# A change to a kernel

A Trainium2 kernel in Tile for eight cores. Each change is traced through the code before it is run; then its result is given, and at the end why.

## The inputs

From the reference program:

~~~python
D_MODEL = 1024
BATCH = 1
SEQ = 1024
DEPTH = 1
A_GROUPS = 4
A_GROUP_CH = 128
A_CHUNK = 128
A_WIDTH = A_GROUPS * A_GROUP_CH
B_HEADS = 4
B_HEAD_DIM = 128
B_CONV = 4
B_CHUNK = 64
B_WIDTH = B_HEADS * B_HEAD_DIM
C_PATTERNS = ((128, 1), (512, 4), (2048, 16))
C_GROUPS = 3
C_HEADS = 4
C_HEAD_DIM = 128
C_BLOCK = 128
C_WIDTH = C_HEADS * C_HEAD_DIM
C_QK_W = C_GROUPS * C_WIDTH
REL_BUCKETS = 32
REL_MAX_DIST = 2048
N_BRANCH = 3
BRANCH_W = 512
N_IN = 2 * A_WIDTH + 4 * B_WIDTH + 2 * B_HEADS + 2 * C_QK_W + C_WIDTH + N_BRANCH * D_MODEL
MOE_GROUPS = 4
MOE_EXPERTS_PER_GROUP = 8
MOE_EXPERTS = MOE_GROUPS * MOE_EXPERTS_PER_GROUP
MOE_TOPK = 2
MOE_FF = 512
MOE_BLOCK = 128
EPS = 1e-6
kernel_name = 'hybrid_gated_parallel_mixers_hier_moe'
~~~

## The kernel

This version passes the check below. Parts that the changes do not touch are left out, as marked.

~~~python
import math
import ml_dtypes
import numpy as np
import concourse.bass as bass
from concourse import mybir
F = mybir.dt.float32
BF = mybir.dt.bfloat16
H = mybir.dt.float16
FR = mybir.dt.float32r
A = mybir.ActivationFunctionType
OP = mybir.AluOpType
AX = mybir.AxisListType
RG = [list(range(8))]
NEG = -30000.0
BIG = 1.0e30
def input_shard_spec():
    r8 = ("core_a", "core_b", "hbm")
    return {
        "w1": (None, r8, None, None),
        "w3": (None, r8, None, None),
        "w2": (None, r8, None, None),
    }
def _bucket(dist):
    n = np.maximum(dist, 0)
    large = 16 + (np.log(np.maximum(n, 1) / 16) / math.log(2048 / 16) * 16).astype(np.int32)
    large = np.minimum(large, 31)
    return np.where(n < 16, n, large).astype(np.int32)
# ... lines 28 to 49 left out
def _consts():
    i = np.arange(128)
    same = (i[:, None] // 64) == (i[None, :] // 64)
    ident = np.eye(128)
# ... lines 54 to 59 left out
    rows = [
# ... lines 61 to 63 left out
        np.tile(i[None, :] + 1, (128, 1)),
# ... lines 65 to 73 left out
NCON = 11
RB0 = 60 * 1024
RC0 = RB0 + 76 * 1024
NBYTES = {F: 4, BF: 2, H: 2, FR: 4, mybir.dt.int32: 4}
class Region:
    def __init__(self, pool, base):
        self.pool, self.top, self.tags = pool, base, {}
    def reserve(self, key, size, bufs=1):
        self.tags[key] = [self.top, size, bufs, 0]
        self.top += size * bufs
    def tile(self, shape, dt, name=None, tag=None, bufs=1, size=None):
        n = NBYTES[dt]
        for d in shape[1:]:
            n *= d
        key = tag or name
        if key not in self.tags:
            slot = (max(n, size or 0) + 63) // 64 * 64
            self.tags[key] = [self.top, slot, bufs, 0]
            self.top += slot * bufs
        ent = self.tags[key]
        base, slot, bufs, cnt = ent
        assert n <= slot, (name, n, slot)
        ent[3] += 1
        return self.pool.tile(shape, dt, name=name, tag="%s_%d" % (key, cnt), offset=base + cnt % bufs * slot)
NC0 = 4
(C_ID, C_TRI, C_ONE, C_IOTA) = range(4)
(C_U, C_SAME, C_MT, C_MP, C_ST, C_BD, C_LEQ) = range(7)
def kernel(tc, ins, outs):
    nc = tc.nc
    V, S, G, T, Y = nc.vector, nc.scalar, nc.gpsimd, nc.tensor, nc.sync
# ... lines 104 to 130 left out
    scr = nc.dram_tensor("bias_scr", [4, 128, 640], BF)
    def mm(o, l, r, start=True, stop=True, chk=False):
        return T.matmul(o, l, r, start=start, stop=stop, skip_group_check=chk)
    def rsqrt_col(dst, src, eps):
        G.tensor_scalar(dst, src, eps, None, OP.add)
        n = dst.shape[0]
        G.tensor_tensor(dst, dst, neghalf[:n, 0:1].to_broadcast(list(dst.shape)), OP.pow)
    from contextlib import ExitStack
    with ExitStack() as es:
        p0 = es.enter_context(tc.sbuf_pool(name="p0", bufs=1))
        ps = [es.enter_context(tc.psum_pool(name="ps", bufs=1))]
        def pj(shape=(128, 512), dt=F, name="pj"):
            return ps[0].tile(list(shape), dt, tag="pj", bufs=3, name=name)
        def sm(shape=(128, 512), dt=F, name="sm"):
            return ps[0].tile(list(shape), dt, tag="sm", bufs=3, name=name)
        def ga(shape=(128, 512), dt=F, name="ga"):
            return ps[0].tile(list(shape), dt, tag="ga", bufs=2, name=name)
        pm_ = es.enter_context(tc.sbuf_pool(name="pm", bufs=1))
        pA = Region(pm_, 0)
        hc = pA.tile([128, 8, 1024], H, tag="hc", name="hc")
        p1 = Region(pm_, RB0)
        pc = Region(pm_, RC0)
# ... lines 153 to 157 left out
        xB = [p1.tile([128, 1024], BF, name="xB%d" % n, tag="s%d" % n) for n in range(4)]
        for n in range(4):
            Y.dma_start(out=xB[n][:], in_=x[bass.ds(pp * 512 + n * 128, 128), :])
        identb = p0.tile([128, 128], BF, name="identb")
        S.dma_start(out=identb[:], in_=idb_d[:])
        xh = p1.tile([16, 1024], BF, tag="sa2", name="xh")
        S.dma_start(out=xh[:], in_=x[bass.ds(spid % 2 * 496, 16), :])
        con = p0.tile([128, NC0, 128], F, name="con")
        Y.dma_start(out=con[:, 0, :], in_=con_d[:][:, 0, :])
        gm = p0.tile([128, 8], BF, name="gm")
        Y.dma_start(out=gm[:], in_=ins["norm_mix_g"][0].rearrange("(k p) -> p k", p=128))
        per = p0.tile([128, 4], F, name="per")
        Y.dma_start(out=per[:], in_=per_d[:][bass.ds(pid, 1)].rearrange("o a b -> (o a) b"))
        cnm = p1.tile([128, NCON - NC0, 128], F, name="cnm")
        wB = p1.tile([128, 4, 8, 128], BF, tag="wB", name="wB")
        wBv = w_in[:, 1024:3072].rearrange("(k p) (j h c) -> p j k h c", p=128, j=4, h=4)
        wba8 = p1.tile([128, 8, 8], BF, name="wba8")
        def load_wB(j):
            Y.dma_start(
                out=wB[:, j], in_=wBv[:, j, :, bass.ds(hh, 1), :].rearrange("p k o c -> p k (o c)")
            )
# ... lines 179 to 181 left out
        cwb = p1.tile([128, 3, 4], BF, name="cwb")
        cwv = ins["b_conv_w"][0].rearrange("q (j h c) -> c j h q", j=3, h=4)
        def load_cw(j):
            Y.dma_start(out=cwb[:, j, :], in_=cwv[:, j, bass.ds(hh, 1), :].rearrange("c o q -> c (o q)"))
# ... lines 186 to 188 left out
        load_cw(2)
        Y.dma_start(out=cnm[:], in_=con_d[:][:, NC0:NCON, :])
        sc8 = p0.tile([128, 2, 4], BF, name="sc8")
        Y.dma_start(out=sc8[:, 0, :], in_=ins["b_a_log"][0:1, :].to_broadcast([128, 4]))
        Y.dma_start(out=sc8[:, 1, :], in_=ins["b_dt_bias"][0:1, :].to_broadcast([128, 4]))
        load_wB(3)
        Y.dma_start(out=con[:, 1:NC0, :], in_=con_d[:][:, 1:NC0, :])
        ngb = p0.tile([128, 1], BF, name="ngb")
        Y.dma_start(out=ngb[:], in_=ins["b_norm_g"][0].rearrange("(p o) -> p o", o=1))
        wCa = pA.tile([128, 4, 8, 128], BF, tag="wst", bufs=4, name="wCa")
        wCb = pA.tile([128, 4, 8, 128], BF, tag="wst", bufs=4, name="wCb")
        wvu = [pA.tile([128, 8, 512], BF, tag="wst", bufs=4, name="wvu%d" % q) for q in range(2)]
        wC = [wCa[:, j] for j in range(4)] + [wCb[:, j] for j in range(3)]
        wCq = w_in[:, 3080:6152].rearrange("(k p) (g h c) -> p g k h c", p=128, g=6, h=4)
        wCv = w_in[:, 6152:6664].rearrange("(k p) (h c) -> p k h c", p=128, h=4)
        for q, c0 in enumerate((512, 0)):
            lastw = Y.dma_start(out=wvu[q][:], in_=w_in[:, c0:c0 + 512].rearrange("(k p) c -> p k c", p=128))
        def load_wC():
          nonlocal lastw
          grd0 = p0.tile([1, 16], H, name="grd0")
          with tc.issue_after(lastw.ins):
            lastw = Y.dma_start(out=grd0[:], in_=ohn[0:1, 0, 0:16])
          with tc.issue_after(lastw.ins):
           for j in range(6):
            Y.dma_start(out=wC[j], in_=wCq[:, j, :, bass.ds(hh, 1), :].rearrange("p k o c -> p k (o c)"))
           Y.dma_start(out=wC[6], in_=wCv[:, :, bass.ds(hh, 1), :].rearrange("p k o c -> p k (o c)"))
        yd = [nc.dram_tensor("yd%d" % q, [1152, 512], BF) for q in range(2)]
        hd = nc.dram_tensor("h2_all", [1024, 1024], BF)
        rbb = pc.tile([32, 12], BF, name="rbb")
        Y.dma_start(out=rbb[:], in_=ins["rel_bias"][:, :])
        btab = pc.tile([33, 4, 640], BF, tag="lg", bufs=2, name="btab", size=5632)
        Y.dma_start(out=btab[:].rearrange("p a c -> p (a c)"), in_=bt_d[:][bass.ds(pp, 1)].rearrange("o a b -> (o a) b"))
        neghalf = p0.tile([128, 1], F, name="neghalf")
        V.memset(neghalf[:], -0.5)
        epst = p0.tile([128, 1], F, name="epst")
        V.memset(epst[:], 4e-6)
        ident = con[:, C_ID, :]
        gmf = p0.tile([128, 8], F, name="gmf")
        V.tensor_copy(gmf[:], gm[:])
        onesf = p0.tile([128, 128], F, name="onesf")
        G.memset(onesf[:], 1.0)
        onesr = p0.tile([128, 128], FR, name="onesr")
# ... lines 231 to 233 left out
        hi = p1.tile([128, 8, 528], BF, tag="hi", name="hi")
        lo = p1.tile([128, 8, 528], BF, tag="lo", name="lo")
        ss5 = p0.tile([128, 5], F, name="ss5")
        V.memset(ss5[:], 1.0)
        jnk = [p1.tile([128, 1024], BF, name="jnk%d" % q, tag="sq", bufs=2) for q in range(2)]
        pxt = [t(shape=(128, 2, 512), dt=BF, name="pxt") for t in (pj, pj, pj, sm)]
        def stat(n):
            if n % 2:
                V.tensor_tensor_reduce(
                    out=jnk[1][:], in0=xB[n][:], in1=xB[n][:], scale=1.0 / 1024, scalar=0.0,
                    op0=OP.mult, op1=OP.add, accum_out=ss5[:, n:n + 1],
                )
            else:
                S.activation(jnk[0][:], xB[n][:], A.Square, scale=1.0 / 32, accum_out=ss5[:, n:n + 1])
# ... lines 248 to 265 left out
        rs5 = p0.tile([128, 5], F, name="rs5")
        G.tensor_tensor(rs5[:], ss5[:], neghalf[:, 0:1].to_broadcast([128, 5]), OP.pow)
        ssh = p0.tile([16, 1], F, name="ssh")
# ... lines 269 to 272 left out
        rsb = p1.tile([128, 528], F, name="rsb")
# ... lines 274 to 277 left out
        ohi = pc.tile([128, 8, 128], BF, name="ohi")
        olo = pc.tile([128, 8, 128], BF, name="olo")
        ohn = pc.tile([128, 8, 128], H, name="ohn")
# ... lines 281 to 286 left out
        phs = p1.tile([128, 8, 16], F, tag="xh", name="phs")
# ... lines 288 to 290 left out
        rso = p0.tile([128, 2], F, name="rso")
# ... lines 292 to 301 left out
        cw = p1.tile([128, 3, 4], F, name="cw")
        with tc.issue_after(anc.ins):
            V.tensor_copy(cw[:, 0:2], cwb[:, 0:2])
        wba = p1.tile([128, 8, 2], BF, name="wba")
# ... lines 306 to 310 left out
        ab = p0.tile([128, 2], F, name="ab")
# ... lines 312 to 314 left out
        silu2 = p1.tile([128, 3, 512], F, name="silu2")
        zs = p1.tile([128, 512], F, name="zs")
        def b_proj(js, ps_):
            prs_ = [ps_(name="pr") for j in js]
            for k in range(8):
                for j, pr in zip(js, prs_):
                    mm(pr[:], wB[:, j, k, :], hi[:, k, 16:528], k == 0, False)
                    mm(pr[:], wB[:, j, k, :], lo[:, k, 16:528], False, k == 7)
            return prs_
        def b_conv(j, pr):
# ... lines 325 to 328 left out
            raw = p1.tile([128, 528], F, tag="raw", bufs=2, name="raw")
# ... lines 330 to 335 left out
            acc = p1.tile([128, 512], F, tag="acc", bufs=2, name="acc")
# ... lines 337 to 341 left out
            th = p1.tile([128, 512], F, tag="th", bufs=2, name="th")
# ... lines 343 to 353 left out
        pbs = p1.tile([128, 4, 2], F, name="pbs")
        V.tensor_tensor(pbs[:], pba[:], rs5[:, 0:4].unsqueeze(2).to_broadcast([128, 4, 2]), OP.mult)
        sp = p1.tile([128, 4], F, name="sp")
        S.activation(sp[:], pbs[:, :, 1], A.Softplus, bias=ab[:, 1:2])
        ea = p1.tile([128, 1], F, name="ea")
        S.activation(ea[:], ab[:, 0:1], A.Exp)
        gg = p1.tile([128, 4], F, name="gg")
        V.tensor_scalar(gg[:], sp[:], ea[:], -1.0, OP.mult, OP.mult)
        be = p1.tile([128, 4], F, name="be")
# ... lines 363 to 367 left out
        for j in (1, 0):
            sq = p1.tile([128, 512], FR, tag="sq", bufs=2, name="sq")
# ... lines 370 to 372 left out
            rts[j] = p1.tile([128, 512], F, tag="rt", bufs=2, name="rt")
# ... lines 374 to 380 left out
        def blk(ap, n):
            return ap[:, n * 128:(n + 1) * 128]
# ... lines 383 to 385 left out
        gc = p1.tile([128, 4], F, name="gc")
        V.tensor_copy(gc[:], pgc[:, 0, :])
        ed = p1.tile([128, 4], F, name="ed")
        V.tensor_tensor(ed[:], pgc[:, 1, :], gc[:], OP.subtract)
        S.activation(ed[:], ed[:], A.Exp)
        egc = p1.tile([128, 4], F, name="egc")
# ... lines 392 to 395 left out
        DT = p1.tile([128, 512], F, tag="raw", bufs=2, name="DT")
        DN = p1.tile([128, 512], F, tag="raw", bufs=2, name="DN")
# ... lines 398 to 402 left out
        qd = p1.tile([128, 512], F, tag="sa2", name="qd")
# ... lines 404 to 408 left out
        egl = p1.tile([128, 8], F, name="egl")
# ... lines 410 to 413 left out
        bm = p1.tile([128, 512], F, tag="th", bufs=2, name="bm")
# ... lines 415 to 423 left out
        L = p1.tile([128, 512], F, tag="s0", name="L")
        for n in range(4):
            lastL = V.scalar_tensor_tensor(blk(L, n), blk(pkk, n), be[:, n:n + 1], blk(DN, n), OP.mult, OP.mult)
        LT = p1.tile([128, 512], F, tag="s1", name="LT")
# ... lines 428 to 432 left out
        at = p1.tile([128, 512], F, tag="th", bufs=2, name="at")
        V.scalar_tensor_tensor(at[:], pkq[:], 128.0 ** -0.5, DT[:], OP.mult, OP.mult)
        def v4(ap):
            return ap.rearrange("p (n c) -> p n c", n=4)
        bdb = cnm[:, C_BD:C_BD + 1, :].to_broadcast([128, 4, 128])
        id4 = con[:, C_ID:C_ID + 1, :].to_broadcast([128, 4, 128])
        X = p1.tile([128, 512], H, tag="s2", name="X")
        XT = p1.tile([128, 512], H, tag="s3", name="XT")
        V.tensor_tensor(v4(X[:]), v4(L[:]), bdb, OP.mult)
        V.tensor_tensor(v4(XT[:]), v4(LT[:]), bdb, OP.mult)
        NN = p1.tile([128, 512], H, name="NN")
        G.tensor_tensor(NN[:], L[:], X[:], OP.subtract)
        R = p1.tile([128, 512], H, tag="acc", bufs=2, name="R")
        V.tensor_tensor(v4(R[:]), id4, v4(XT[:]), OP.subtract)
        def sqmm(l, r, name):
            p = sm(name=name)
            for n in range(4):
                mm(blk(p, n), blk(l, n), blk(r, n))
            return p
        def h16(tag, name):
            return p1.tile([128, 512], H, tag=tag, bufs=2, name=name)
        Xp, XTp = X, XT
        for rnd in range(3):
# ... lines 456 to 463 left out
            Rn = p1.tile([128, 512], H, tag="acc", bufs=2, name="Rn")
            V.tensor_tensor(Rn[:], R[:], prr[:], OP.add)
            R = Rn
# ... lines 467 to 470 left out
        QT = h16("XTn", "QT")
        S.activation(QT[:], pq1[:], A.Copy)
        pq0 = sqmm(R, NN, "pq0")
        Q = h16("Xn", "Q")
# ... lines 475 to 478 left out
        ZT = h16("Xn", "ZT")
# ... lines 480 to 487 left out
        th = p1.tile([128, 512], F, tag="sq", bufs=2, name="thz")
# ... lines 489 to 492 left out
        ng = p1.tile([128, 1], F, name="ng")
# ... lines 494 to 501 left out
        big1 = p1.tile([128, 2, 4, 256], F, tag="hi", name="big1")
        big2 = p1.tile([128, 2, 4, 256], F, tag="lo", name="big2")
        big3 = p1.tile([128, 2, 8, 128], F, tag="wB", name="big3")
# ... lines 505 to 507 left out
        bh = p1.tile([128, 4], F, name="bh")
        V.tensor_scalar(bh[:], be[:], 0.5, None, OP.mult)
        bg = p1.tile([128, 4], F, name="bg")
        V.tensor_tensor(bg[:], be[:], egc[:], OP.mult)
        for n in range(4):
            S.activation(rhs[:, n, 0:128], blk(pvt, n), A.Copy, scale=bh[:, n:n + 1])
            S.activation(rhs[:, n, 128:256], blk(pkt, n), A.Copy, scale=bg[:, n:n + 1])
            for c in range(2):
                V.tensor_scalar(kd[:, 2 * n + c, :], blk(pkt, n), ed[:, n:n + 1], per[:, 2 + c:3 + c], OP.mult, OP.mult)
        def pairs(lhs, rhs_, out_):
            for half in range(2):
                py = sm((128, 2, 256), name="py")
                for q in range(2):
                    n = half * 2 + q
                    mm(py[:, q, :], blk(lhs, n), rhs_[:, n, :])
                out_(slice(half * 2, half * 2 + 2), py)
        rh16 = p1.tile([128, 4, 256], H, tag="rt", bufs=2, name="rh16")
        yy16 = p1.tile([128, 4, 256], H, tag="rt", bufs=2, name="yy16")
        V.tensor_copy(rh16[:, 0:2], rhs[:, 0:2])
        G.tensor_copy(rh16[:, 2:4], rhs[:, 2:4])
        def to16(hs, py):
            (S.activation(yy16[:, hs, :], py[:], A.Copy) if hs.start else V.tensor_copy(yy16[:, hs, :], py[:]))
        def first(hs, py):
            V.tensor_copy(ya_[:, hs, :], py[:])
            G.tensor_tensor(y0[:, hs, :], rhs[:, hs, :], ya_[:, hs, :], OP.subtract)
        def resid(hs, py):
            V.tensor_tensor(rh16[:, hs, :], y0[:, hs, :], py[:], OP.subtract)
        def correct(hs, py):
            V.tensor_tensor(ya_[:, hs, :], ya_[:, hs, :], py[:], OP.add)
# ... lines 537 to 553 left out
        st = p1.tile([128, 9, 128], F, tag="silu2", name="st")
        gp = p1.tile([128, 8, 128], F, tag="hi", name="gp")
        gq = p1.tile([128, 512], F, tag="raw", bufs=2, name="gq")
# ... lines 557 to 573 left out
        for c in range(1, 8):
            mm(pgq[:, c * 64:(c + 1) * 64], gp[:, c, :], qd[:, c * 64:(c + 1) * 64])
        S.activation(gq[:, 64:512], pgq[:, 64:512], A.Copy)
        po = sm(name="po")
        for n in range(4):
            mm(blk(po, n), ya_[:, n, 0:128], blk(at, n), n == 0, False)
        for c in range(1, 8):
            mm(po[:, c * 64:(c + 1) * 64], st[:, c, :], qd[:, c * 64:(c + 1) * 64], False, False)
        stsc = V.tensor_scalar(
            st[:, 0, :], sall[:, bass.ds(vh * 2, 1), :].rearrange("p o f -> p (o f)"), s1c, None, OP.mult
        )
        pomm = mm(po[:], st[:, 0, :], gq[:], False, True)
        osb = p1.tile([128, 512], F, tag="acc", bufs=2, name="osb")
        S.activation(osb[:], po[:], A.Copy)
        sq = p1.tile([128, 512], FR, tag="sq", bufs=2, name="sqo")
        V.tensor_tensor(sq[:], osb[:], osb[:], OP.mult)
# ... lines 590 to 592 left out
        rt = p1.tile([128, 512], F, tag="raw", bufs=2, name="rto")
        eps6 = p0.tile([128, 1], F, name="eps6")
        V.memset(eps6[:], 1e-6)
        S.activation(rt[:], pn[:], A.Ln, scale=1.0 / 128, bias=eps6[:])
        S.activation(rt[:], rt[:], A.Exp, scale=-0.5)
        V.tensor_tensor(osb[:], osb[:], rt[:], OP.mult)
        ysnd = p1.tile([128, 4, 2, 256], H, tag="wB", name="ysnd")
        for s_ in range(2):
            S.activation(ysnd[:, :, s_, 0:128], v4(osb[:]), A.Copy)
            V.tensor_tensor(ysnd[:, :, s_, 128:256], v4(osb[:]), ysnd[:, :, s_, 0:128], OP.subtract)
        yrb = p0.tile([128, 8, 256], H, name="yrb")
        with tc.collective(replica_groups=RG, shared_outs=[yrb[:]], sems=1) as cc:
            (rv,) = cc.sems
            inc = cc.remote_dma_broadcast_einops(
                yrb[:], ysnd[:].rearrange("p h s f -> p (h s) f"), remote_sem=rv, rearrange="R p S f -> S p R f"
            )
            cc.wait_inc(rv, inc, acquire=[yrb[:]])
        lng = pc.tile([128, 2, 512], BF, name="lng")
        Y.dma_start(out=lng[:, 0, :], in_=ins["a_ln_g"][0:1, :].to_broadcast([128, 512]))
        Y.dma_start(out=lng[:, 1, :], in_=ins["a_ln_b"][0:1, :].to_broadcast([128, 512]))
        wsb = pc.tile([128, 4, 128], BF, name="wsb")
        Y.dma_start(out=wsb[:], in_=ins["a_w_s"][0].rearrange("g t s -> t g s"))
        bsb = pc.tile([128, 4], BF, name="bsb")
        Y.dma_start(out=bsb[:], in_=ins["a_b_s"][0].rearrange("g t -> t g"))
        hcv = hc[:].rearrange("p (h s) (k i q) -> p s h k i q", s=2, k=8, q=2)
        tq = tpid % 2
        def toks(k, other, s0=0, s1=2, h0=0, h1=4):
            q_ = (1 - tq) if other else tq
            return hcv[:, s0:s1, h0:h1, k, :, bass.ds(q_, 1)].rearrange("p s h i o -> p s h (i o)")
        rbf = pc.tile([33, 3], BF, name="rbf")
        V.memset(rbf[:], 1.0)
        with tc.issue_after(lastL.ins):
          V.tensor_copy(
            rbf[:32, :], rbb[:].rearrange("b (g h) -> b g h", g=3)[:, :, bass.ds(vh, 1)].rearrange("b g o -> b (g o)")
        )
        brow = pc.tile([128, 4, 640], BF, tag="lg", bufs=2, name="brow")
        for a, g in ((0, 0), (1, 0), (2, 1), (3, 2)):
            for c0, c1 in ((0, 512), (512, 640)):
                pb_ = ga((128, c1 - c0), name="pb_")
                mm(pb_[:], rbf[:, g:g + 1].to_broadcast([33, 128]), btab[:, a, c0:c1])
                S.activation(brow[:, a, c0:c1], pb_[:], A.Copy)
        S.dma_start(out=scr[:, :, :].rearrange("a p c -> p a c"), in_=brow[:])
        bias = pc.tile([128, 1408], BF, name="bias")
# ... lines 636 to 638 left out
        qTc = pc.tile([128, 3, 512], BF, name="qTc")
        kTc = pc.tile([128, 2048], BF, name="kTc")
        kofs = (0, 1024, 1536)
        for g in range(3):
            pq = pj(name="pq")
            for k in range(8):
                mm(pq[:], wC[g][:, k, :], toks(k, 0), k == 0, k == 7)
            S.activation(qTc[:, g, :], pq[:], A.Copy, scale=128.0 ** -0.5)
            for half in range(2 if g == 0 else 1):
                pk2 = pj(name="pk2")
                for k in range(8):
                    mm(pk2[:], wC[3 + g][:, k, :], toks(k, half), k == 0, k == 7)
                S.activation(kTc[:, kofs[g] + half * 512:kofs[g] + (half + 1) * 512], pk2[:], A.Copy)
        vt = pc.tile([128, 8, 128], BF, name="vt")
        vT = pc.tile([128, 2, 512], BF, name="vT")
        for o_ in range(2):
            pv = pj(name="pv")
            for k in range(8):
                mm(pv[:], wC[6][:, k, :], toks(k, o_), k == 0, k == 7)
            S.activation(vT[:, o_, :], pv[:], A.Copy)
        pvt8 = pj((128, 8, 128), BF, name="pvt8")
        for n in range(8):
            T.transpose(pvt8[:, n, :], vT[:, n // 4, n % 4 * 128:n % 4 * 128 + 128], identb[:])
        S.activation(vt[:], pvt8[:], A.Copy)
        ycs = p0.tile([128, 8, 64], BF, name="ycs")
        def att_logits(b):
# ... lines 665 to 678 left out
            lg = pc.tile([128, 1408], F, tag="lg", bufs=2, name="lg")
            mx = pc.tile([128, 4], F, tag="mx", bufs=2, name="mx")
# ... lines 681 to 692 left out
        def att_soft(b, m0, m1, w0, w1_, w2_, lg, mx, secs):
            nm = pc.tile([128, 1], F, tag="nm", bufs=2, name="nm")
            V.tensor_reduce(nm[:], mx[:], AX.X, OP.max)
            V.tensor_scalar(nm[:], nm[:], -1.0, None, OP.mult)
            P = pc.tile([128, 1408], BF, tag="P", bufs=2, name="P")
            dn = pc.tile([128, 4], F, tag="dn", bufs=2, name="dn")
            for si, (o0, wd, pin) in enumerate(secs):
                S.activation(P[:, o0:o0 + wd], lg[:, o0:o0 + wd], A.Exp, bias=nm[:], accum_out=dn[:, si:si + 1])
            rd = pc.tile([128, 1], F, tag="rd", bufs=2, name="rd")
            V.tensor_reduce(rd[:], dn[:], AX.X, OP.add)
            V.reciprocal(rd[:], rd[:])
            Pn = pc.tile([128, 6, 128], BF, tag="Pn", bufs=2, name="Pn")
# ... lines 705 to 708 left out
            V.tensor_scalar(Pf[:, 512:512 + w0], P[:, 512 - w0:512], rd[:], None, OP.mult)
            return m0, Pn
        def att_out(b, m0, Pn):
            slots = [(m, m) for m in range(b + 1)] + [(4 + m - m0, 4 + m) for m in range(m0, b + 1)]
            ptp = pj((128, 6, 128), BF, name="ptp")
            PT = pc.tile([128, 6, 128], BF, tag="PT", bufs=2, name="PT")
            for sl, _ in slots:
                T.transpose(ptp[:, sl, :], Pn[:, sl, :], identb[:])
            V.tensor_copy(PT[:, 0:b + 1, :], ptp[:, 0:b + 1, :])
            S.activation(PT[:, 4:4 + b + 1 - m0, :], ptp[:, 4:4 + b + 1 - m0, :], A.Copy)
            pyc = pj((128, 128), name="pyc")
            for i_, (sl, vtile) in enumerate(slots):
                mm(pyc[:], vt[:, vtile, :], PT[:, sl, :], i_ == 0, i_ == len(slots) - 1)
            ydst = ycs[:].rearrange("p (h s) f -> p s h f", s=2)[:, b // 2, b * 2 % 4:b * 2 % 4 + 2, :]
            S.activation(ydst, pyc[:].rearrange("p (d c) -> p d c", d=2), A.Copy)
        st_ = att_soft(0, *att_logits(0))
        for b in range(4):
            with ExitStack() as eb:
                if b >= 1:
                    eb.enter_context(tc.issue_after(stsc.ins))
                nx = att_logits(b + 1) if b < 3 else None
                att_out(b, *st_)
                if nx:
                    st_ = att_soft(b + 1, *nx)
        ycr = p0.tile([128, 8, 64], BF, name="ycr")
        with tc.collective(replica_groups=RG, shared_outs=[ycr[:]], sems=1, stream="c") as cc:
            (rv,) = cc.sems
            inc = cc.remote_dma_broadcast_einops(ycr[:], ycs[:], remote_sem=rv, rearrange="R p S f -> S p R f")
            cc.wait_inc(rv, inc, acquire=[ycr[:]])
        def lo_pass(p, lhs, src, k0, last):
            for q in range(4):
                mm(p, lhs[:, k0 + q, :], src[:, q, :], False, last and q == 3)
        def own_proj(c0, name, w=None):
            p = ga(name=name)
            for k in range(8):
                mm(p[:], ohi[:, k, :], w[:, k, :], k == 0, False)
            for q in range(2):
                lo_pass(p[:], olo, w[:, 4 * q:4 * q + 4, :], 4 * q, q == 1)
            return p
        bsf = pc.tile([128, 4], F, name="bsf")
        with tc.issue_after(lastL.ins):
            V.tensor_copy(bsf[:], bsb[:])
        pws = ga((128, 4, 128), BF, name="pws")
        for g in range(4):
            T.transpose(pws[:, g, :], wsb[:, g, :], identb[:])
        wsT = pc.tile([128, 4, 128], F, name="wsT")
        V.tensor_tensor(wsT[:], pws[:], cnm[:, C_LEQ:C_LEQ + 1, :].to_broadcast([128, 4, 128]), OP.mult)
        pvv = own_proj(512, "pvv", wvu[0])
        vv = pc.tile([128, 512], F, name="vv")
        S.activation(vv[:], pvv[:], A.Gelu_apprx_tanh, scale=rso[:, 0:1])
        puu = own_proj(0, "puu", wvu[1])
        uu = pc.tile([128, 512], F, name="uu")
        S.activation(uu[:], puu[:], A.Gelu_apprx_tanh, scale=rso[:, 0:1])
        bst = pc.tile([128, 6], F, name="bst")
        V.bn_stats(bst[:], vv[:])
        mv = pc.tile([128, 2], F, name="mv")
        V.bn_aggr(mv[:], bst[:])
        rsv = pc.tile([128, 1], F, name="rsv")
        rsqrt_col(rsv[:], mv[:, 1:2], 1e-6)
        V.tensor_scalar(vv[:], vv[:], mv[:, 0:1], rsv[:], OP.subtract, OP.mult)
        V.tensor_tensor(vv[:], vv[:], lng[:, 0, :], OP.mult)
        V.tensor_tensor(vv[:], vv[:], lng[:, 1, :], OP.add)
        psv = ga((128, 4, 128), name="psv")
        for g in range(4):
            mm(psv[:, g, :], wsT[:, g, :], vv[:, g * 128:(g + 1) * 128])
        for g in range(4):
            gs = slice(g * 128, (g + 1) * 128)
            V.scalar_tensor_tensor(uu[:, gs], psv[:, g, :], bsf[:, g:g + 1], uu[:, gs], OP.add, OP.mult)
        pya = ga((128, 4, 128), name="pya")
        for g in range(4):
            T.transpose(pya[:, g, :], uu[:, g * 128:(g + 1) * 128], ident)
        yah = p0.tile([128, 4, 128], H, name="yah")
        yal = p0.tile([128, 4, 128], H, name="yal")
        S.activation(yah[:], pya[:], A.Copy)
        V.tensor_tensor(yal[:], pya[:], yah[:], OP.subtract)
        gt = pA.tile([128, 3, 1024], F, tag="gt", name="gt")
        zt = p0.tile([128, 256], BF, name="zt")
        G.memset(zt[:], 0.0)
        for q in range(2):
            Y.dma_start(
                out=yd[q][:, :].rearrange("(p k) f -> p (k f)", p=128).rearrange("p (k f) -> p k f", f=256),
                in_=zt[:].unsqueeze(1).to_broadcast([128, 18, 256]),
            )
        pw = Region(pm_, RB0)
        hcx = Region(pm_, 0)
        w1s, w3s, w2s = [None] * 4, [None] * 4, [None] * 4
        for t_, nm_, e_ in (
            (w1s, "w1", 0), (w3s, "w3", 0), (w1s, "w1", 1), (w3s, "w3", 1), (w2s, "w2", 0), (w2s, "w2", 1),
            (w1s, "w1", 2), (w3s, "w3", 2), (w2s, "w2", 2), (w1s, "w1", 3), (w3s, "w3", 3), (w2s, "w2", 3),
        ):
            t_[e_] = (hcx if e_ == 0 and nm_ != "w2" else pw).tile(
                [128, 4, 1024] if nm_ == "w2" else [128, 8, 512], BF, name="%ss%d" % (nm_, e_)
            )
        def ew(t, src):
            return Y.dma_start(out=t[:], in_=src.rearrange("(k p) c -> p k c", p=128))
        lastd = None
        def after(fn):
            nonlocal lastd
            if lastd is None:
                lastd = fn()
                return
            with tc.issue_after(lastd.ins):
                lastd = fn()
        def ld_e(t, nm, e):
            return lambda: ew(t[e], ins[nm][0, e])
        wgt = [None] * 6
        def ld_g(j):
            def f():
                wgt[j] = pA.tile([128, 8, 512], BF, tag="wst", bufs=4, name="wg%d" % j)
                return ew(wgt[j], w_in[:, 6664 + j * 512:7176 + j * 512])
            return f
        def ld_wbr(b):
            def f():
                wbrt[b] = pA.tile([128, 4, 1024], BF, tag="wst", bufs=4, name="wbr%d" % b)
                return ew(wbrt[b], ins["w_branch"][0, b])
            return f
        wbrt = [None, None, None]
        after(ld_g(0))
        after(ld_g(1))
        after(ld_e(w1s, "w1", 0))
        after(ld_e(w3s, "w3", 0))
        after(ld_g(2))
        after(ld_g(3))
        after(ld_e(w1s, "w1", 1))
        after(ld_g(4))
        after(ld_e(w3s, "w3", 1))
        after(ld_g(5))
        after(ld_wbr(0))
        after(ld_e(w2s, "w2", 0))
        after(ld_wbr(2))
        after(ld_wbr(1))
        for j in range(6):
            ge = ExitStack()
            if j >= 3:
                ge.enter_context(tc.issue_after(pomm.ins))
            pg = own_proj(6664 + j * 512, "pg", wgt[j])
            ge.close()
            S.activation(gt[:, j // 2, (j % 2) * 512:(j % 2 + 1) * 512], pg[:], A.Tanh, scale=rso[:, 1:2])
        wbrA = wbrt[0]
        for hf in range(2):
            cs = slice(hf * 512, (hf + 1) * 512)
            bra = ga(name="bra")
            for k in range(4):
                mm(bra[:], yah[:, k, :], wbrA[:, k, cs], k == 0, False)
            lo_pass(bra[:], yal, wbrA[:, :, cs], 0, True)
            V.scalar_tensor_tensor(gt[:, 0, cs], gt[:, 0, cs], 1.0, bra[:], OP.add, OP.mult)
        pl = Region(pm_, pw.top)
        gfb = pl.tile([128, 1024], BF, name="gfb")
        gob = pl.tile([128, 1024], BF, name="gob")
        wr = pl.tile([128, 8, 36], BF, name="wr")
        xo = pl.tile([128, 1024], BF, name="xo")
        rc = pl.tile([128, 8, 4, 3], H, name="rc")
        c2 = p0.tile([128, 2], F, name="c2")
        Y.dma_start(out=c2[:], in_=c2_d[:])
        gfc = p0.tile([128, 8], BF, name="gfc")
        Y.dma_start(out=gfc[:], in_=ins["norm_ffn_g"][0].rearrange("(k p) -> p k", p=128))
        wos = [None, None]
        def ld_wos(b):
            def f():
                wos[b] = pA.tile([128, 4, 1024], BF, tag="wst", bufs=4, name="wos%d" % b)
                return ew(wos[b], ins["w_out"][0, b * 512:(b + 1) * 512])
            return f
        after(ld_wos(0))
        after(ld_wos(1))
        wbr = wbrt
        after(lambda: Y.dma_start(out=xo[:], in_=x[bass.ds((pp * 4 + hh) * 128, 128), :]))
        after(lambda: Y.dma_start(out=wr[:, :, 0:4], in_=ins["w_group"][0].rearrange("(k p) c -> p k c", p=128)))
        after(lambda: Y.dma_start(out=wr[:, :, 4:36], in_=ins["w_expert"][0].rearrange("(k p) c -> p k c", p=128)))
        after(lambda: Y.dma_start(out=gfb[:], in_=ins["norm_ffn_g"][0:1, :].to_broadcast([128, 1024])))
        after(lambda: Y.dma_start(out=rc[:], in_=rc_d[:]))
        after(lambda: Y.dma_start(out=gob[:], in_=ins["final_norm_g"].rearrange("(o d) -> o d", o=1).to_broadcast([128, 1024])))
        for nm, t, e in (("w2", w2s, 1), ("w1", w1s, 2), ("w3", w3s, 2), ("w2", w2s, 2)):
            after(ld_e(t, nm, e))
        yc = pl.tile([128, 4, 128], BF, tag="hd", bufs=4, name="yc")
        for q in range(2):
# ... lines 884 to 887 left out
        for hf in range(2):
            cs = slice(hf * 512, (hf + 1) * 512)
            brc = ga(name="brc")
            for k in range(4):
                mm(brc[:], yc[:, k, :], wbr[2][:, k, cs], k == 0, k == 3)
            V.scalar_tensor_tensor(gt[:, 2, cs], gt[:, 2, cs], 1.0, brc[:], OP.add, OP.mult)
            V.tensor_tensor(gt[:, 0, cs], gt[:, 0, cs], gt[:, 2, cs], OP.add)
        yb = pl.tile([128, 4, 256], H, tag="xT", bufs=2, name="yb")
# ... lines 896 to 899 left out
        mh = pl.tile([128, 8, 128], H, tag="xT", bufs=2, name="mh")
        ml = pl.tile([128, 8, 128], H, name="ml")
        for hf in range(2):
            cs = slice(hf * 512, (hf + 1) * 512)
            brb = ga(name="brb")
            for k in range(4):
                mm(brb[:], yb[:, k, 0:128], wbr[1][:, k, cs], k == 0, False)
            lo_pass(brb[:], yb[:, :, 128:256], wbr[1][:, :, cs], 0, True)
            V.scalar_tensor_tensor(gt[:, 1, cs], gt[:, 1, cs], 1.0, brb[:], OP.add, OP.mult)
            V.tensor_tensor(gt[:, 0, cs], gt[:, 0, cs], gt[:, 1, cs], OP.add)
            pm = sm((128, 4, 128), name="pm")
            for q in range(4):
                T.transpose(pm[:, q, :], gt[:, 0, (hf * 4 + q) * 128:(hf * 4 + q + 1) * 128], ident)
            ks = slice(hf * 4, hf * 4 + 4)
            S.activation(mh[:, ks, :], pm[:], A.Copy)
            V.tensor_tensor(ml[:, ks, :], pm[:], mh[:, ks, :], OP.subtract)
        x2 = pl.tile([128, 1024], F, name="x2")
        h2T = pl.tile([128, 8, 128], F, name="h2T")
        jk = pl.tile([128, 1024], BF, tag="th_", name="jk")
        xg = pl.tile([128, 1024], F, name="xg")
        ss2 = p0.tile([128, 2], F, name="ss2")
# ... lines 921 to 935 left out
        rs2 = p0.tile([128, 1], F, name="rs2")
        V.tensor_scalar(rs2[:], ss2[:, 0:1], ss2[:, 1:2], 1e-6, OP.add, OP.add)
        G.tensor_tensor(rs2[:], rs2[:], neghalf[:], OP.pow)
        h2b = pl.tile([128, 1024], BF, name="h2b")
        S.activation(h2b[:, 0:512], xg[:, 0:512], A.Copy, scale=rs2[:])
        V.tensor_scalar(h2b[:, 512:1024], xg[:, 512:1024], rs2[:], None, OP.mult)
        wrf = pl.tile([128, 8, 36], F, name="wrf")
# ... lines 943 to 946 left out
        gmx = p0.tile([128, 1], F, name="gmx")
        V.tensor_reduce(gmx[:], plg[:, 0:4], AX.X, OP.max)
        oh = p0.tile([128, 4], F, name="oh")
        V.tensor_scalar(oh[:], plg[:, 0:4], gmx[:], None, OP.is_equal)
        sel4 = p0.tile([128, 4, 8], F, name="sel4")
# ... lines 952 to 954 left out
        sel = p0.tile([128, 8], F, name="sel")
        V.tensor_reduce(sel[:], sel4[:].rearrange("p g e -> p e g"), AX.X, OP.add)
        t8 = p0.tile([128, 8], F, name="t8")
        V.max(t8[:], sel[:])
        ngx = p0.tile([128, 2], F, name="ngx")
        V.tensor_scalar(ngx[:, 0:1], gmx[:], rs2[:], -1.0, OP.mult, OP.mult)
        V.tensor_scalar(ngx[:, 1:2], t8[:, 0:1], rs2[:], -1.0, OP.mult, OP.mult)
        eg = p0.tile([128, 4], F, name="eg")
        den = p0.tile([128, 1], F, name="den")
        S.activation(eg[:], plg[:, 0:4], A.Exp, scale=rs2[:], bias=ngx[:, 0:1], accum_out=den[:])
        e8 = p0.tile([128, 8], F, name="e8")
        S.activation(e8[:], sel[:], A.Exp, scale=rs2[:], bias=ngx[:, 1:2])
        g8 = p0.tile([128, 8], F, name="g8")
        V.scalar_tensor_tensor(g8[:], sel[:], t8[:, 1:2], e8[:], OP.is_ge, OP.mult)
        dd2 = p0.tile([128, 1], F, name="dd2")
# ... lines 970 to 972 left out
        gw = p0.tile([128, 4, 8], F, name="gw")
# ... lines 974 to 977 left out
        gall = pl.tile([128, 8, 32], F, tag="hd", bufs=4, name="gall")
        hdv = hd[:, :].rearrange("(r p) f -> p r f", p=128)
        with tc.collective(replica_groups=RG, shared_outs=[hd[:, :], gall[:]], sems=3) as cc:
# ... lines 981 to 988 left out
            )
            cc.wait_inc(cc.sems[1], i1, acquire=[gall[:]])
            cc.wait_inc(cc.sems[0], i0, acquire=[hd[:, :]])
            cc.wait_inc(cc.sems[2], i2, acquire=[hd[:, :]])
        tri16 = p0.tile([128, 2, 128], BF, name="tri16")
        with tc.issue_after(lastL.ins):
            V.tensor_copy(tri16[:], con[:, C_TRI:C_TRI + 2, :])
        itx = pl.tile([128, 128, 8], H, name="itx")
        G.tensor_copy(itx[:], con[:, C_IOTA, :].unsqueeze(2).to_broadcast([128, 128, 8]))
        gmy = gall[:, :, bass.ds(vpid * 4, 4)]
        msk = p0.tile([128, 4, 8], BF, name="msk")
# ... lines 1000 to 1004 left out
        pos = p0.tile([128, 4, 8], H, name="pos")
# ... lines 1006 to 1010 left out
        mxc = p0.tile([128, 1], F, name="mxc")
        mxi = p0.tile([128, 1], mybir.dt.int32, name="mxi")
        Sm = pA.tile([128, 4, 128, 8], H, tag="wst", bufs=4, name="Sm")
        def gather(e, q=None):
            V.tensor_tensor(Sm[:, e], itx[:], pos[:, e:e + 1, :].to_broadcast([128, 128, 8]), OP.is_equal)
            psl = sm((128, 3), name="psl")
            for j in range(8):
                mm(psl[:], Sm[:, e, :, j], rc[:, j, e, :], j == 0, j == 7)
            gii = p0.tile([128, 2], mybir.dt.int32, tag="gii", bufs=4, name="gii")
            V.tensor_copy(gii[:, 0:1], psl[:, 0:1])
            dum = p0.tile([128, 1], F, tag="dum", bufs=4, name="dum")
            V.tensor_scalar(dum[:], psl[:, 0:1], c2[:, 0:1], None, OP.add)
            V.scalar_tensor_tensor(gii[:, 1:2], psl[:, 1:2], c2[:, 1:2], dum[:], OP.mult, OP.add)
            slg = p0.tile([128, 1], F, tag="slg", bufs=4, name="slg")
            V.tensor_copy(slg[:], psl[:, 2:3])
            xe = pl.tile([128, 1024], BF, tag="xe", bufs=4, name="xe")
            G.indirect_dma_start(xe[:], None, hd[:, :], bass.IndirectOffsetOnAxis(ap=gii[:, 0:1], axis=0))
            return xe, gii, slg
        def hidden(e, xe):
            pst = sm((128, 8, 128), BF, name="pst")
            for k in range(8):
                T.transpose(pst[:, k, :], xe[:, k * 128:(k + 1) * 128], identb[:])
            xt_ = pl.tile([128, 8, 128], BF, tag="xT", bufs=2, name="xT")
            V.tensor_copy(xt_[:, 0:4], pst[:, 0:4])
            S.activation(xt_[:, 4:8], pst[:, 4:8], A.Copy)
            ph1, ph3 = pj((128, 4, 128), name="ph1"), pj((128, 4, 128), name="ph3")
            for ph_, w in ((ph1, w1s[e]), (ph3, w3s[e])):
                for f in range(4):
                    fs = slice(f * 128, (f + 1) * 128)
                    for k in range(8):
                        mm(ph_[:, f, :], w[:, k, fs], xt_[:, k, :], k == 0, k == 7)
            th_ = pl.tile([128, 4, 128], F, tag="th_", name="th_")
            S.activation(th_[:], ph1[:], A.Tanh, scale=0.5)
            V.scalar_tensor_tensor(th_[:], th_[:], 1.0, ph1[:], OP.add, OP.mult)
            hd_ = pl.tile([128, 4, 128], BF, tag="hd", bufs=4, name="hd")
            V.scalar_tensor_tensor(hd_[:], th_[:], 0.5, ph3[:], OP.mult, OP.mult)
            return hd_
        def outp(e, hd_, gii, slg, q):
            py_ = ga(name="py_")
            for f in range(4):
                mm(py_[:], hd_[:, f, :], w2s[e][:, f, q * 512:(q + 1) * 512], f == 0, f == 3)
            ye = pl.tile([128, 512], BF, tag="ye", bufs=4, name="ye")
            S.activation(ye[:], py_[:], A.Copy, scale=slg[:])
            G.indirect_dma_start(
                yd[q][:, :], bass.IndirectOffsetOnAxis(ap=gii[:, 1:2], axis=0), ye[:], None, compute_op=OP.add
            )
        gs_ = [gather(e) for e in range(4)]
        grd = p0.tile([1, 16], BF, name="grd")
        after(lambda: Y.dma_start(out=grd[:], in_=gs_[3][0][0:1, 0:16]))
        for nm, t in (("w1", w1s), ("w3", w3s), ("w2", w2s)):
            after(ld_e(t, nm, 3))
        V.tensor_reduce(mxc[:], pct[:], AX.X, OP.max)
        V.tensor_copy(mxi[:], mxc[:])
        cnt = nc.values_load(mxi[0:1, 0:1], min_val=0, max_val=1024)
        hds = []
        for e in range(4):
            hds.append(hidden(e, gs_[e][0]))
            outp(e, hds[e], gs_[e][1], gs_[e][2], 0)
        for e in range(4):
            outp(e, hds[e], gs_[e][1], gs_[e][2], 1)
        def more(rd_):
            with tc.If(cnt > 128 * rd_):
                V.tensor_scalar(pos[:], pos[:], -128.0, None, OP.add)
                for e in range(4):
                    xe, gii, slg = gather(e)
                    h_ = hidden(e, xe)
                    for q in range(2):
                        outp(e, h_, gii, slg, q)
                if rd_ < 7:
                    more(rd_ + 1)
        more(1)
        yin = [pA.tile([128, 8, 512], BF, tag="wst", bufs=4, name="yin%d" % q) for q in range(2)]
        with tc.collective(replica_groups=RG, shared_outs=[yin[0][:], yin[1][:]], sems=2) as cc:
            incs = [
                cc.remote_dma_broadcast_einops(
                    yin[q][:], yd[q][0:1024, :].rearrange("(s p) f -> p s f", p=128), remote_sem=cc.sems[q],
                    rearrange="R p S f -> S p R f",
                )
                for q in range(2)
            ]
            for q in range(2):
                cc.wait_inc(cc.sems[q], incs[q], acquire=[yin[q][:]])
        ssf = p0.tile([128, 2], F, name="ssf")
        of = [pl.tile([128, 512], BF, tag="ye", bufs=4, name="of%d" % q) for q in range(2)]
        for hf in range(2):
            cs = slice(hf * 512, (hf + 1) * 512)
            pf = pj(name="pf")
            for r in range(8):
                mm(pf[:], identb[:], yin[hf][:, r, :], r == 0, r == 7)
            V.tensor_tensor(x2[:, cs], x2[:, cs], pf[:], OP.add)
            S.activation(of[hf][:], x2[:, cs], A.Square, scale=1.0 / 32, accum_out=ssf[:, hf:hf + 1])
        rsf = p0.tile([128, 1], F, name="rsf")
        V.tensor_scalar(rsf[:], ssf[:, 0:1], ssf[:, 1:2], 1e-6, OP.add, OP.add)
        G.tensor_tensor(rsf[:], rsf[:], neghalf[:], OP.pow)
        oall = [pA.tile([128, 8, 512], BF, name="oall%d" % q, tag="wst", bufs=4) for q in range(2)]
        for q in range(2):
            cs = slice(q * 512, (q + 1) * 512)
            V.scalar_tensor_tensor(of[q][:], x2[:, cs], rsf[:], gob[:, cs], OP.mult, OP.mult)
        with tc.collective(replica_groups=RG, shared_outs=[oall[0][:], oall[1][:]], sems=2) as cc:
            incs = [
                cc.remote_dma_broadcast_einops(oall[q][:], of[q][:], remote_sem=cc.sems[q], repeat="R p f -> S p R f")
                for q in range(2)
            ]
            for q in range(2):
                cc.wait_inc(cc.sems[q], incs[q], acquire=[oall[q][:]])
        for q in range(2):
            for s_ in range(2):
# ... lines 1118 to 1122 left out
~~~

## The check

Each version is built for the chip and then run in the instruction-level simulator with its race detector on. The run must end, and the outputs must be finite and agree with the reference within bounds. A version can fail by a data race, a semaphore race, a deadlock, NaN or inf, wrong values, a read of memory that it has not written, or a refusal by the build. The simulator fills memory that was never written with NaN and refuses most reads of bytes that still belong to an earlier tile. Tile gives a tile its slot at its first write; tiles of one tag take their slots in the order in which the code first writes them, while other ready work may be reordered; a deadlock over slots is found when the kernel is built.

## Change 1, to the kernel above

~~~diff
--- before.py
+++ after.py
@@ -195,9 +195,9 @@
         Y.dma_start(out=con[:, 1:NC0, :], in_=con_d[:][:, 1:NC0, :])
         ngb = p0.tile([128, 1], BF, name="ngb")
         Y.dma_start(out=ngb[:], in_=ins["b_norm_g"][0].rearrange("(p o) -> p o", o=1))
+        wvu = [pA.tile([128, 8, 512], BF, tag="wst", bufs=4, name="wvu%d" % q) for q in range(2)]
         wCa = pA.tile([128, 4, 8, 128], BF, tag="wst", bufs=4, name="wCa")
         wCb = pA.tile([128, 4, 8, 128], BF, tag="wst", bufs=4, name="wCb")
-        wvu = [pA.tile([128, 8, 512], BF, tag="wst", bufs=4, name="wvu%d" % q) for q in range(2)]
         wC = [wCa[:, j] for j in range(4)] + [wCb[:, j] for j in range(3)]
         wCq = w_in[:, 3080:6152].rearrange("(k p) (g h c) -> p g k h c", p=128, g=6, h=4)
         wCv = w_in[:, 6152:6664].rearrange("(k p) (h c) -> p k h c", p=128, h=4)
@@ -614,6 +614,52 @@
         Y.dma_start(out=wsb[:], in_=ins["a_w_s"][0].rearrange("g t s -> t g s"))
         bsb = pc.tile([128, 4], BF, name="bsb")
         Y.dma_start(out=bsb[:], in_=ins["a_b_s"][0].rearrange("g t -> t g"))
+        def lo_pass(p, lhs, src, k0, last):
+            for q in range(4):
+                mm(p, lhs[:, k0 + q, :], src[:, q, :], False, last and q == 3)
+        def own_proj(c0, name, w=None):
+            p = ga(name=name)
+            for k in range(8):
+                mm(p[:], ohi[:, k, :], w[:, k, :], k == 0, False)
+            for q in range(2):
+                lo_pass(p[:], olo, w[:, 4 * q:4 * q + 4, :], 4 * q, q == 1)
+            return p
+        bsf = pc.tile([128, 4], F, name="bsf")
+        with tc.issue_after(lastL.ins):
+            V.tensor_copy(bsf[:], bsb[:])
+        pvv = own_proj(512, "pvv", wvu[0])
+        vv = pc.tile([128, 512], F, name="vv")
+        S.activation(vv[:], pvv[:], A.Gelu_apprx_tanh, scale=rso[:, 0:1])
+        puu = own_proj(0, "puu", wvu[1])
+        uu = pc.tile([128, 512], F, name="uu")
+        S.activation(uu[:], puu[:], A.Gelu_apprx_tanh, scale=rso[:, 0:1])
+        bst = pc.tile([128, 6], F, name="bst")
+        V.bn_stats(bst[:], vv[:])
+        mv = pc.tile([128, 2], F, name="mv")
+        V.bn_aggr(mv[:], bst[:])
+        rsv = pc.tile([128, 1], F, name="rsv")
+        rsqrt_col(rsv[:], mv[:, 1:2], 1e-6)
+        V.tensor_scalar(vv[:], vv[:], mv[:, 0:1], rsv[:], OP.subtract, OP.mult)
+        V.tensor_tensor(vv[:], vv[:], lng[:, 0, :], OP.mult)
+        V.tensor_tensor(vv[:], vv[:], lng[:, 1, :], OP.add)
+        pws = ga((128, 4, 128), BF, name="pws")
+        for g in range(4):
+            T.transpose(pws[:, g, :], wsb[:, g, :], identb[:])
+        wsT = pc.tile([128, 4, 128], F, name="wsT")
+        V.tensor_tensor(wsT[:], pws[:], cnm[:, C_LEQ:C_LEQ + 1, :].to_broadcast([128, 4, 128]), OP.mult)
+        psv = ga((128, 4, 128), name="psv")
+        for g in range(4):
+            mm(psv[:, g, :], wsT[:, g, :], vv[:, g * 128:(g + 1) * 128])
+        for g in range(4):
+            gs = slice(g * 128, (g + 1) * 128)
+            V.scalar_tensor_tensor(uu[:, gs], psv[:, g, :], bsf[:, g:g + 1], uu[:, gs], OP.add, OP.mult)
+        pya = ga((128, 4, 128), name="pya")
+        for g in range(4):
+            T.transpose(pya[:, g, :], uu[:, g * 128:(g + 1) * 128], ident)
+        yah = p0.tile([128, 4, 128], H, name="yah")
+        yal = p0.tile([128, 4, 128], H, name="yal")
+        S.activation(yah[:], pya[:], A.Copy)
+        V.tensor_tensor(yal[:], pya[:], yah[:], OP.subtract)
         hcv = hc[:].rearrange("p (h s) (k i q) -> p s h k i q", s=2, k=8, q=2)
         tq = tpid % 2
         def toks(k, other, s0=0, s1=2, h0=0, h1=4):
@@ -735,52 +781,6 @@
             (rv,) = cc.sems
             inc = cc.remote_dma_broadcast_einops(ycr[:], ycs[:], remote_sem=rv, rearrange="R p S f -> S p R f")
             cc.wait_inc(rv, inc, acquire=[ycr[:]])
-        def lo_pass(p, lhs, src, k0, last):
-            for q in range(4):
-                mm(p, lhs[:, k0 + q, :], src[:, q, :], False, last and q == 3)
-        def own_proj(c0, name, w=None):
-            p = ga(name=name)
-            for k in range(8):
-                mm(p[:], ohi[:, k, :], w[:, k, :], k == 0, False)
-            for q in range(2):
-                lo_pass(p[:], olo, w[:, 4 * q:4 * q + 4, :], 4 * q, q == 1)
-            return p
-        bsf = pc.tile([128, 4], F, name="bsf")
-        with tc.issue_after(lastL.ins):
-            V.tensor_copy(bsf[:], bsb[:])
-        pws = ga((128, 4, 128), BF, name="pws")
-        for g in range(4):
-            T.transpose(pws[:, g, :], wsb[:, g, :], identb[:])
-        wsT = pc.tile([128, 4, 128], F, name="wsT")
-        V.tensor_tensor(wsT[:], pws[:], cnm[:, C_LEQ:C_LEQ + 1, :].to_broadcast([128, 4, 128]), OP.mult)
-        pvv = own_proj(512, "pvv", wvu[0])
-        vv = pc.tile([128, 512], F, name="vv")
-        S.activation(vv[:], pvv[:], A.Gelu_apprx_tanh, scale=rso[:, 0:1])
-        puu = own_proj(0, "puu", wvu[1])
-        uu = pc.tile([128, 512], F, name="uu")
-        S.activation(uu[:], puu[:], A.Gelu_apprx_tanh, scale=rso[:, 0:1])
-        bst = pc.tile([128, 6], F, name="bst")
-        V.bn_stats(bst[:], vv[:])
-        mv = pc.tile([128, 2], F, name="mv")
-        V.bn_aggr(mv[:], bst[:])
-        rsv = pc.tile([128, 1], F, name="rsv")
-        rsqrt_col(rsv[:], mv[:, 1:2], 1e-6)
-        V.tensor_scalar(vv[:], vv[:], mv[:, 0:1], rsv[:], OP.subtract, OP.mult)
-        V.tensor_tensor(vv[:], vv[:], lng[:, 0, :], OP.mult)
-        V.tensor_tensor(vv[:], vv[:], lng[:, 1, :], OP.add)
-        psv = ga((128, 4, 128), name="psv")
-        for g in range(4):
-            mm(psv[:, g, :], wsT[:, g, :], vv[:, g * 128:(g + 1) * 128])
-        for g in range(4):
-            gs = slice(g * 128, (g + 1) * 128)
-            V.scalar_tensor_tensor(uu[:, gs], psv[:, g, :], bsf[:, g:g + 1], uu[:, gs], OP.add, OP.mult)
-        pya = ga((128, 4, 128), name="pya")
-        for g in range(4):
-            T.transpose(pya[:, g, :], uu[:, g * 128:(g + 1) * 128], ident)
-        yah = p0.tile([128, 4, 128], H, name="yah")
-        yal = p0.tile([128, 4, 128], H, name="yal")
-        S.activation(yah[:], pya[:], A.Copy)
-        V.tensor_tensor(yal[:], pya[:], yah[:], OP.subtract)
         gt = pA.tile([128, 3, 1024], F, tag="gt", name="gt")
         zt = p0.tile([128, 256], BF, name="zt")
         G.memset(zt[:], 0.0)
@@ -825,10 +825,10 @@
         wbrt = [None, None, None]
         after(ld_g(0))
         after(ld_g(1))
+        after(ld_g(2))
+        after(ld_g(3))
         after(ld_e(w1s, "w1", 0))
         after(ld_e(w3s, "w3", 0))
-        after(ld_g(2))
-        after(ld_g(3))
         after(ld_e(w1s, "w1", 1))
         after(ld_g(4))
         after(ld_e(w3s, "w3", 1))
@@ -877,7 +877,7 @@
         after(lambda: Y.dma_start(out=gfb[:], in_=ins["norm_ffn_g"][0:1, :].to_broadcast([128, 1024])))
         after(lambda: Y.dma_start(out=rc[:], in_=rc_d[:]))
         after(lambda: Y.dma_start(out=gob[:], in_=ins["final_norm_g"].rearrange("(o d) -> o d", o=1).to_broadcast([128, 1024])))
-        for nm, t, e in (("w2", w2s, 1), ("w1", w1s, 2), ("w3", w3s, 2), ("w2", w2s, 2)):
+        for nm, t, e in (("w2", w2s, 1), ("w1", w1s, 2)):
             after(ld_e(t, nm, e))
         yc = pl.tile([128, 4, 128], BF, tag="hd", bufs=4, name="yc")
         for q in range(2):
@@ -1057,8 +1057,8 @@
         gs_ = [gather(e) for e in range(4)]
         grd = p0.tile([1, 16], BF, name="grd")
         after(lambda: Y.dma_start(out=grd[:], in_=gs_[3][0][0:1, 0:16]))
-        for nm, t in (("w1", w1s), ("w3", w3s), ("w2", w2s)):
-            after(ld_e(t, nm, 3))
+        for nm, t, e in (("w3", w3s, 2), ("w2", w2s, 2), ("w1", w1s, 3), ("w3", w3s, 3), ("w2", w2s, 3)):
+            after(ld_e(t, nm, e))
         V.tensor_reduce(mxc[:], pct[:], AX.X, OP.max)
         V.tensor_copy(mxi[:], mxc[:])
         cnt = nc.values_load(mxi[0:1, 0:1], min_val=0, max_val=1024)
@@ -1066,8 +1066,6 @@
         for e in range(4):
             hds.append(hidden(e, gs_[e][0]))
             outp(e, hds[e], gs_[e][1], gs_[e][2], 0)
-        for e in range(4):
-            outp(e, hds[e], gs_[e][1], gs_[e][2], 1)
         def more(rd_):
             with tc.If(cnt > 128 * rd_):
                 V.tensor_scalar(pos[:], pos[:], -128.0, None, OP.add)
@@ -1081,13 +1079,17 @@
         more(1)
         yin = [pA.tile([128, 8, 512], BF, tag="wst", bufs=4, name="yin%d" % q) for q in range(2)]
         with tc.collective(replica_groups=RG, shared_outs=[yin[0][:], yin[1][:]], sems=2) as cc:
-            incs = [
-                cc.remote_dma_broadcast_einops(
-                    yin[q][:], yd[q][0:1024, :].rearrange("(s p) f -> p s f", p=128), remote_sem=cc.sems[q],
-                    rearrange="R p S f -> S p R f",
+            incs = []
+            for q in range(2):
+                if q:
+                    for e in range(4):
+                        outp(e, hds[e], gs_[e][1], gs_[e][2], 1)
+                incs.append(
+                    cc.remote_dma_broadcast_einops(
+                        yin[q][:], yd[q][0:1024, :].rearrange("(s p) f -> p s f", p=128), remote_sem=cc.sems[q],
+                        rearrange="R p S f -> S p R f",
+                    )
                 )
-                for q in range(2)
-            ]
             for q in range(2):
                 cc.wait_inc(cc.sems[q], incs[q], acquire=[yin[q][:]])
         ssf = p0.tile([128, 2], F, name="ssf")
~~~

### Trace

1. The diff, hunk by hunk.
   - a. `wvu` takes its two `wst` tiles before `wCa` and `wCb`.
   - b. The A branch (`lo_pass`, `own_proj`, `bsf`, `pvv` to `yal`) moves ahead of the bias and C projections. It touches `ga` PSUM tiles and region `pc`, and `pws`/`wsT` now follow `vv`.
   - c. The old copy of that block is removed.
   - d. `ld_g(2)` and `ld_g(3)` move ahead of `w1s[0]` and `w3s[0]`.
   - e. The `w3s[2]` and `w2s[2]` loads leave the early chain.
   - f. They reappear after `grd`, before the loads for expert 3.
   - g. The loop `outp(..., 1)` over four experts is removed from before `more(1)`.
   - h. That loop now stands inside the last-but-one collective, between its two broadcasts and after `more(1)`. It touches `ga`, `ye`, `hd`, `gii`, `slg` and `yd[1]`.

2. Hunk a. `Region.tile` puts tile number cnt at `base + cnt % bufs * slot`, with 8192-byte slots. The order is now wvu0 0, wvu1 1, wCa 2, wCb 3, wg0 0, wg1 1, wg2 2, wg3 3, wg4 0, wg5 1, wbr0 2, wbr2 3, wbr1 0, wos0 1, wos1 2, Sm 3, yin0 0, yin1 1, oall0 2, oall1 3. Does an occupant have to outlive its successor's write? wg0 and wg1 wait for the `pvv` and `puu` matmuls, which the code now places earlier. wg2 and wg3 wait for the last reads of `wC[0..3]` and `wC[4..6]`, in the C projections. All those readers stand before the loads and need none of them, so the slots turn over in order.

3. Hunks b and c. Who writes each moved operand first? `wvu` is loaded by `lastw`, and `ohi`, `olo` and `rso` are made in the opening part. `lng`, `wsb` and `bsb` are loaded just above the new place, and `lastL` is bound at `L`. `own_proj` and `lo_pass` are now defined earlier, so the later gate projections and branches still find them. `wsT` is written before `psv` reads it. `cnm` is in `p1` and is only read sooner.

4. The `ga` order with two buffers becomes pvv, puu, pws, psv, pya, then the eight `pb_`. pws waits for the Gelu that empties pvv, and psv waits for the one that empties puu. pya waits for the `wsT` multiply that reads pws, and that multiply needs nothing later. The accumulation chain in `own_proj` starts with `k == 0` and ends with `last and q == 3`, unchanged. In the PSUM tiles split by `g`, each group is finished before the next begins, so clearing written-bits loses no partial sum (the Trainium skill's PSUM page on zero regions).

5. Region `pc` now places bsf, vv, uu and the rest before rbf, bias and the attention tiles. The same keys with the same sizes are reserved, so the top does not move. `pl` starts at 60 KiB + 80 KiB = 140 KiB, over `pc`. Could a `pl` tile be needed by a `pc` reader that it waits for? gfb, gob, wr, xo and rc lie between 143360 and 150272, inside the `lg` slots (139328 to 150592), which did not move. yc and yb lie over ohi, olo, ohn and lng. The A and C work reads no `pl` tile, so no cycle arises here.

6. Hunk d. `hcx` puts `w1s[0]` and `w3s[0]` on bytes 0 to 16383, which are `hc`. Those loads wait for the last `toks` read. wg2 and wg3 wait only for projections that finish without a later Y load, so the chain of `after` proceeds.

7. Hunks e and f. `w3s[2]` and `w2s[2]` have fixed places in `pw`, set by the unchanged `tile` loop. Both loads stand before `hidden(2, ...)` and `outp(2, ...)`, so the reads follow their writers. `grd` waits for `gs_[3][0]`, which comes from a gather that needs no expert weight. This closes.

8. Hunks g and h: which tiles now live across `more(1)`? `outp(e, hds[e], gs_[e][1], gs_[e][2], 1)` reads `hds[e]`, the `gii` of the first gathers, and their `slg`. All twelve tiles are still to be read when the conditional block is reached.

9. Does that block need those slots? `gather` takes `gii = p0.tile([128, 2], ..., tag="gii", bufs=4)` and `slg` with `bufs=4`. The four first gathers fill all four slots of each. Inside `tc.If(cnt > 128 * rd_)`, e = 0 takes a fifth gii, which needs one of those four slots. Its release needs every reader of that tile, and one reader is the q = 1 scatter placed after the block. e = 1, 2 and 3 meet the same for the other three slots.

10. `hd` repeats it. The counts are yc 0, gall 1, hds0 2, hds1 3, hds2 4, hds3 5, giving slots 0, 1, 2, 3, 0, 1. The first `h_` in the block has count 6, slot 2, the bytes of hds0. The matmuls of the moved `outp(0, ..., 1)` still have to read hds0.

11. Can the scheduler lift the moved `outp` calls ahead of the block and free the slots? A conditional is scheduled as one unit, and work that depends on it cannot precede it. The block's own `outp` calls write py_ tiles of tag `ga`, and tiles of one tag are first written in code order, so the moved py_ come after the block's. The moved scatter into `yd[1]` also follows the block's scatter into `yd[1]`, an accumulate onto the same DRAM that must be ordered. So the block waits for the moved `outp`, and the moved `outp` waits for the block.

12. Does the runtime value of `cnt` rescue it? The slots are assigned when the kernel is built, for the body of the `If` whether or not it is taken. In the earlier code all eight `outp` calls stood before `more(1)`, so every reader preceded the block. The cycle holds for any input.

13. The rest of hunk h. The broadcast of `yd[0]` follows all q = 0 scatters and the block; the broadcast of `yd[1]` follows the moved scatters in code. The list `incs` still has two entries, matched to `cc.sems[0]` and `cc.sems[1]`. Nothing here would be met before the slot cycle.

14. Weighing. Left-out parts (`_consts`, `att_logits`, `att_soft`, `b_conv`) do not bear on the finding. Steps 2 to 7 close. Steps 9 to 11 give a slot cycle over `gii`, `slg` and `hd` that needs no particular timing and appears at build time. An overwritten `hds[0]` would be the symptom only if releases were ignored. The forecast is a deadlock over slots.

Verdict before the run: it deadlocks (chance of passing: 4 in 100).

### Result

The version deadlocked.

~~~text
concourse.bass_interp.DeadlockException: Deadlock detected!
Tile gii_2194 (needed by I-2182, BassTileConditionalBlock from kernel.py::1070) is waiting for a slot of tag 'gii' (without tag= or offset=, a tile's tag is its name) of pool 'p0' (bufs=4); all of that tag's slots are held by gii_1713, gii_1734, gii_1755, gii_1776.
If the tiles on a line above must be live at the same time, raise bufs= for their tag or give some of them another tag.
Core 0, ins I-5672, InstRemoteDMABroadcastHostgenTriggerAnt from kernel.py::1088 deadlocked waiting for instruction I-4163, InstDMACopy from kernel.py::1054 to complete in instruction I-5672
Core 0, ins I-5672, InstRemoteDMABroadcastHostgenTriggerAnt from kernel.py::1088 deadlocked waiting for instruction I-5409, InstDMACopy from kernel.py::1054 to complete in instruction I-5672
Core 0, ins I-5672, InstRemoteDMABroadcastHostgenTriggerAnt from kernel.py::1088 deadlocked waiting for instruction I-4661
~~~

## Trying a fix

Step 9 found it: gii_2194, needed by conditional I-2182 at line 1070, waits for gii_1713, gii_1734, gii_1755 and gii_1776, the first gathers' four tiles. Steps 8, 10 and 11 cover slg, hd and scheduling. The wait list is cut after I-4661. Separate conditional slots preserve the moved loop.

~~~diff
--- before.py
+++ after.py
@@ -1012,20 +1012,26 @@
         mxi = p0.tile([128, 1], mybir.dt.int32, name="mxi")
         Sm = pA.tile([128, 4, 128, 8], H, tag="wst", bufs=4, name="Sm")
-        def gather(e, q=None):
+        def gather(e, rnd=0):
             V.tensor_tensor(Sm[:, e], itx[:], pos[:, e:e + 1, :].to_broadcast([128, 128, 8]), OP.is_equal)
             psl = sm((128, 3), name="psl")
             for j in range(8):
                 mm(psl[:], Sm[:, e, :, j], rc[:, j, e, :], j == 0, j == 7)
-            gii = p0.tile([128, 2], mybir.dt.int32, tag="gii", bufs=4, name="gii")
+            if rnd:
+                gii = pl.tile([128, 2], mybir.dt.int32, tag="wrf", name="giim")
+            else:
+                gii = p0.tile([128, 2], mybir.dt.int32, tag="gii", bufs=4, name="gii")
             V.tensor_copy(gii[:, 0:1], psl[:, 0:1])
             dum = p0.tile([128, 1], F, tag="dum", bufs=4, name="dum")
             V.tensor_scalar(dum[:], psl[:, 0:1], c2[:, 0:1], None, OP.add)
             V.scalar_tensor_tensor(gii[:, 1:2], psl[:, 1:2], c2[:, 1:2], dum[:], OP.mult, OP.add)
-            slg = p0.tile([128, 1], F, tag="slg", bufs=4, name="slg")
+            if rnd:
+                slg = pl.tile([128, 1], F, tag="wr", name="slgm")
+            else:
+                slg = p0.tile([128, 1], F, tag="slg", bufs=4, name="slg")
             V.tensor_copy(slg[:], psl[:, 2:3])
             xe = pl.tile([128, 1024], BF, tag="xe", bufs=4, name="xe")
             G.indirect_dma_start(xe[:], None, hd[:, :], bass.IndirectOffsetOnAxis(ap=gii[:, 0:1], axis=0))
             return xe, gii, slg
-        def hidden(e, xe):
+        def hidden(e, xe, rnd=0):
             pst = sm((128, 8, 128), BF, name="pst")
             for k in range(8):
@@ -1043,5 +1049,8 @@
             S.activation(th_[:], ph1[:], A.Tanh, scale=0.5)
             V.scalar_tensor_tensor(th_[:], th_[:], 1.0, ph1[:], OP.add, OP.mult)
-            hd_ = pl.tile([128, 4, 128], BF, tag="hd", bufs=4, name="hd")
+            if rnd:
+                hd_ = pl.tile([128, 4, 128], BF, tag="ml", name="hdm")
+            else:
+                hd_ = pl.tile([128, 4, 128], BF, tag="hd", bufs=4, name="hd")
             V.scalar_tensor_tensor(hd_[:], th_[:], 0.5, ph3[:], OP.mult, OP.mult)
             return hd_
@@ -1071,6 +1080,6 @@
                 V.tensor_scalar(pos[:], pos[:], -128.0, None, OP.add)
                 for e in range(4):
-                    xe, gii, slg = gather(e)
-                    h_ = hidden(e, xe)
+                    xe, gii, slg = gather(e, 1)
+                    h_ = hidden(e, xe, 1)
                     for q in range(2):
                         outp(e, h_, gii, slg, q)
~~~

The conditional now takes gii, slg and hidden tiles from the bytes of wrf, wr and ml, likely dead since the router and output projection. Sizes 8, 4 and 1024 fit slots of 1152, 576 and 2048, so no space is added. One buffer each serializes rounds without needing a later reader. The first twelve tiles stay live safely. The main risk is a hidden fault from ordinary work standing inside the collective. Chance of passing: 77 in 100.

The patched version passed the check.

The run confirms that separate slots end the cycle with the moved loop kept, and it shows no fault from compute inside the collective; the patched version was not run on a chip. The patch cures the fault. That `wrf`, `wr` and `ml` are dead was a guess resting partly on left-out lines.

## Why change 1 failed

The deciding rule comes from Tile: a slot is freed only after all accesses of its tile, and a conditional block is scheduled as one unit. Before the change, all eight `outp` calls stood before `more(1)`, so no reader of the first gathers' tiles was behind the block. The message does not name which edge of step 11, the `ga` order or the scatters into `yd[1]`, holds the moved calls.

On a chip. The build stops while the instructions are being ordered, so no program exists and nothing reaches a chip.

The trace in hindsight. The forecast of the trace was right. Steps 8, 9 and 11 decided it. The message confirms the `gii` tag; it lists no `slg` or `hd` tile, so those parts of the cycle in steps 9 and 10 were not separately shown, and the patch moved all three at once.

One detail of step 5 is false by the printed lines: `yb` is the first `xT` tile and ends at 156416, while `lng` starts no earlier than 156736, so "yc and yb lie over ohi, olo, ohn and lng" does not hold for `lng`. `mh`, the second `xT` tile, can reach `lng`. The step's conclusion does not turn on this.

The patched version keeps hunks a to h and passes, which settles the doubts about them together for the simulator; no run tested one of them alone. Step 5's untouched region tops rested partly on left-out lines.

To carry over. When calls move past a conditional block that takes tiles of the same tags, count the slots still held by tiles those calls read; if too few are left for the block, or, for tiles placed by offset, if the block's tiles lie on bytes those calls still read, and something orders the moved calls behind the block, the two wait on each other. Two cures are to put the readers back before the block, or to give the block slots of its own.
